# A change to a kernel

A Trainium2 kernel in raw Bass. Each change is traced through the code before it is run; then its result is given, and at the end why.

## The inputs

From the reference program:

~~~python
D_MODEL = 1024
BATCH = 1
SEQ = 512
DEPTH = 2
N_MIXERS = 2
CHUNK = 128
GMLP_WIDTH = D_MODEL
GMLP_GROUPS = 8
GMLP_GROUP_DIM = GMLP_WIDTH // GMLP_GROUPS
RWKV_HEAD = 64
RWKV_HEADS = D_MODEL // RWKV_HEAD
DECAY_LORA = 64
AAA_LORA = 64
MV_LORA = 32
GATE_LORA = 160
D_FF = 4 * D_MODEL
N_A = (DEPTH + 1) // 2
N_B = DEPTH // 2
N_VRES = max(N_B - 1, 0)
ALPHA = (2.0 * DEPTH) ** 0.25
BETA = (8.0 * DEPTH) ** -0.25
LN_EPS = 1e-5
GN_EPS = 64e-5
kernel_name = 'hybrid_gmlp_rwkv7_deepnorm_trunk'
~~~

The reference program's inputs, by name, type and shape:

~~~text
x: float32 [1, 512, 1024]
ln1_g: float32 [2, 1024]
ln1_b: float32 [2, 1024]
ln2_g: float32 [2, 1024]
ln2_b: float32 [2, 1024]
ffn_w1: float32 [2, 1024, 4096]
ffn_w2: float32 [2, 4096, 1024]
gm_w_in: float32 [1, 1024, 2048]
gm_vn_g: float32 [1, 1024]
gm_vn_b: float32 [1, 1024]
gm_ws: float32 [1, 8, 128, 128]
gm_bs: float32 [1, 8, 128]
gm_w_out: float32 [1, 1024, 1024]
rw_mu: float32 [1, 6, 1024]
rw_w_rkv: float32 [1, 3, 1024, 1024]
rw_w0: float32 [1, 1024]
rw_w1: float32 [1, 1024, 64]
rw_w2: float32 [1, 64, 1024]
rw_a0: float32 [1, 1024]
rw_a1: float32 [1, 1024, 64]
rw_a2: float32 [1, 64, 1024]
rw_g1: float32 [1, 1024, 160]
rw_g2: float32 [1, 160, 1024]
rw_k_k: float32 [1, 1024]
rw_k_a: float32 [1, 1024]
rw_r_k: float32 [1, 16, 64]
rw_gn_g: float32 [1, 1024]
rw_gn_b: float32 [1, 1024]
rw_w_o: float32 [1, 1024, 1024]
rw_v0: float32 [0, 1024]
rw_v1: float32 [0, 1024, 32]
rw_v2: float32 [0, 32, 1024]
~~~

## The kernel

This version passes the check below. Parts that the changes do not touch are left out, as marked.

~~~python
import math
from contextlib import ExitStack
import concourse.bass as bass
from concourse import mybir
P = 128
SLOTS = 4
LN_EPS = 1e-5
GN_EPS = 64e-5
BASE = 8
LEVELS = (8, 16)
Q = 32
ALU = mybir.AluOpType
# ... lines 13 to 32 left out
def trunk(nc, x, ln1_g, ln1_b, ln2_g, ln2_b, ffn_w1, ffn_w2, gm_w_in, gm_vn_g, gm_vn_b, gm_ws, gm_bs,
          gm_w_out, rw_mu, rw_w_rkv, rw_w0, rw_w1, rw_w2, rw_a0, rw_a1, rw_a2, rw_g1, rw_g2, rw_k_k,
          rw_k_a, rw_r_k, rw_gn_g, rw_gn_b, rw_w_o, out):
    _, S, D = x.shape
    depth, _, FF = ffn_w1.shape
    GROUPS = gm_ws.shape[1]
    TT, KT, FT = S // P, D // P, FF // P
    ALPHA = (2.0 * depth) ** 0.25
    HALF = D // 2
    HEADS, N = rw_r_k.shape[1:]
    LORA, GLORA = rw_w1.shape[2], rw_g1.shape[2]
    HH = HEADS // 2
# ... lines 45 to 47 left out
    assert (S, D, HALF) == (512, 1024, 512) and GROUPS == KT and HH * N == HALF
    def rows(w, c0=0):
        v = w.rearrange("(k p) n -> k p n", p=P)
        return lambda k: v[k, :, c0:c0 + D]
# ... lines 52 to 54 left out
    stream = [("v", "rows", KT, rows(gm_w_in[0], D)), ("u", "columns", KT, columns(gm_w_in[0][:, 0:D])),
              ("gm_out", "rows", KT, rows(gm_w_out[0])),
              ("up0", "columns", FT, columns(ffn_w1[0])), ("down0", "rows", FT, rows(ffn_w2[0])),
              ("key", "rows", KT, rows(rw_w_rkv[0, 1])), ("receptance", "rows", KT, rows(rw_w_rkv[0, 0])),
              ("value", "rows", KT, rows(rw_w_rkv[0, 2])), ("rw_out", "rows", KT, rows(rw_w_o[0])),
              ("up1", "columns", FT, columns(ffn_w1[1])), ("down1", "rows", FT, rows(ffn_w2[1]))]
    KIND, COUNT = {s[0]: s[1] for s in stream}, {s[0]: s[2] for s in stream}
    row_products = [s[0] for s in stream if s[1] == "rows"]
    SLABS = sum(s[2] for s in stream)
    first_slab, first_act, at, act_at = {}, {}, 0, 0
    for name, kind, count, _ in stream:
        first_slab[name] = at
        at += count
        if kind == "rows":
            first_act[name] = act_at
            act_at += count
    with ExitStack() as ctx:
        here = [(nc.sbuf_base + 31) // 32 * 32]
        def sb(name, shape, dtype=F32, at=None):
            size = 4
            for s in shape[1:]:
                size *= s
            where = here[0] if at is None else at
            if at is None:
                here[0] += (size + 31) // 32 * 32
            place[name] = where
            return nc.alloc_sbuf_tensor_at(name, shape, dtype, offset=where)
        place = {}
        def sem(name):
            return ctx.enter_context(nc.semaphore(name))
        raw = sb("raw", [P, SLOTS, D])
        w_hi = sb("w_hi", [P, SLOTS, D], F32R)
        w_lo = sb("w_lo", [P, SLOTS, D], F32R)
        a_hi = sb("a_hi", [P, SLOTS, S], F32R)
        a_lo = sb("a_lo", [P, SLOTS, S], F32R)
        PAD = 8
        xT = sb("xT", [P, KT, PAD + S])
        x_tok = sb("x_tok", [P, TT, D])
        xT_hi = sb("xT_hi", [P, KT, S], F32R)
        xT_lo = sb("xT_lo", [P, KT, S], F32R)
        big = sb("big", [P, FT, S])
        gains = sb("gains", [P, 2, D])
        ident = sb("ident", [P, P])
        relu = sb("relu", [P, 2, S])
        stats = sb("stats", [P, 2, 6])
        mean_var = sb("mean_var", [P, 2])
        std = sb("std", [P, 1])
        rstd = sb("rstd", [P, 1])
        v_tok = sb("v_tok", [P, TT, D], at=place["big"])
        uT = sb("uT", [P, KT, S], at=place["big"] + 16384)
        gatedT = sb("gatedT", [P, KT, S], at=place["big"] + 32768)
        ws_in = sb("ws_in", [P, GROUPS, P], at=place["big"] + 49152)
        wsT = sb("wsT", [P, GROUPS, P], at=place["big"] + 53248)
        bs_all = sb("bs_all", [P, GROUPS, P], at=place["big"] + 57344)
        cursor = [0, 0]
        def over(name, shape):
            size = 4
            for n in shape[1:]:
                size *= n
            where, cursor[0] = cursor[0], cursor[0] + (size + 31) // 32 * 32
            assert cursor[0] <= cursor[1], name
            return sb(name, shape, at=where)
        cursor[:] = place["big"] + (FT * S - 4 * D) * 4, place["gains"]
        k_k, k_a, r_k = (over(name, [P, D]) for name in ("k_k", "k_a", "r_k"))
        start = over("start", [P, 2, PAIRS, P])
        cursor[:] = place["relu"], place["relu"] + 4 * D
        keep_before = over("keep_before", [P, 2, P])
        keep_block = over("keep_block", [P, P])
        keep_near = over("keep_near", [P, Q])
        keep_level = [over(f"keep_level{b}", [P, Q]) for b in LEVELS]
        cumulate = over("cumulate", [P, P])
# ... lines 126 to 141 stand in the diff
        stage = over("stage", [P, 2, D])
        cursor[:] = place["xT_hi"], place["k_k"]
        early = over("early", [P, 2, 4, HALF])
        late = over("late", [P, 3, 2, HALF])
        SIG, AA, KK, RR = range(4)
        GG, VV = range(2)
        tok_ar = over("tok_ar", [P, 2, HALF])
        tok_bk = over("tok_bk", [P, 3, 2, HALF])
        A_, R_, B_, K_ = range(4)
        turned4 = over("turned4", [P, 2, PAIRS, 4, P])
        p_prev0, p_inv0, p_mid0 = (sb(name, [P, HALF], at=place["turned4"] + (PAIRS * 4 * P + m * HALF) * 4)
                                   for m, name in enumerate(("p_prev0", "p_inv0", "p_mid0")))
        kkn, scratch, k_gain = (over(name, [P, HALF]) for name in ("kkn", "scratch", "k_gain"))
        block_n = over("block_n", [P, HH, BASE])
        xs, y_square, rk, bonus_v = (over(name, [P, HALF]) for name in ("xs", "y_square", "rk", "bonus_v"))
        yc = over("yc", [P, 2, HALF])
        cursor[:] = place["raw"] + D * 4, place["x_tok"]
        gram = over("gram", [P, 2, HH, 4, P])
        B_A, B_R, K_A, K_R = range(4)
        inverse = over("inverse", [P, 2, HH, 2 * Q])
        diag, in_block, grown, grown_t, left = (over(name, [P, HH, Q]) for name in
                                                ("diag", "in_block", "grown", "grown_t", "left"))
        level_m = [over(f"level_m{b}", [P, HH, Q]) for b in LEVELS]
        block_inv = over("block_inv", [P, HH, BASE])
        terms = over("terms", [P, HH, BASE, BASE])
        spread = over("spread", [P, BASE, HH, BASE])
        us, p_mid, p_inv, p_prev = (over(name, [P, HALF]) for name in ("us", "p_mid", "p_inv", "p_prev"))
        k_rest = over("k_rest", [P, D])
        assert cursor[0] <= cursor[1] - TT * D * 4
        cursor[0] = cursor[1] - TT * D * 4
        y_tok = over("y_tok", [P, TT, D])
        yT = sb("yT", [P, KT, S], at=place["early"])
        gn = sb("gn", [P, 2, D], at=place["gains"])
        mu = sb("mu", [P, 6, KT])
        mu_rows = sb("mu_rows", [6 * KT, P])
        halves = sb("halves", [P, 2])
        select = sb("select", [P, BASE])
        decays = sb("decays", [P, 3, PAIRS, 2])
        passing = sb("passing", [P, PAIRS])
        small = sb("small", [P, 11, HH])
        SQ, NORM, RNORM, YSUM, YVAR, YSTD, YR, BONUS = range(8)
        proj = nc.dram_tensor("proj", (6, TT, P, D), F32, kind="Internal").ap()
        bank = [ctx.enter_context(nc.psum_tensor(f"bank{b}", [P, S], F32)) for b in range(8)]
        raw_in = [sem(f"raw_in{j}") for j in range(SLOTS)]
        w_hi_ready, w_lo_ready, slab_used = sem("w_hi_ready"), sem("w_lo_ready"), sem("slab_used")
        a_hi_ready, a_lo_ready = sem("a_hi_ready"), sem("a_lo_ready")
        tile_summed = sem("tile_summed")
        bank_read = sem("bank_read")
        squared = sem("squared")
# ... lines 191 to 199 left out
        lora_in, rw_in, gn_in = sem("lora_in"), sem("rw_in"), sem("gn_in")
        lora_mixed, lora_used, lora_summed, low_ready = sem("lora_mixed"), sem("lora_used"), sem("lora_summed"), sem("low_ready")
        bank_projected, proj_read = sem("bank_projected"), sem("proj_read")
# ... lines 203 to 229 left out
        CUM, HALVES, X_BANK, U_BANK, Y_BANK, LEVEL, ROWS = 4, 5, 2, 3, 7, 0, 1
# ... lines 231 to 238 left out
        def quadrant(m):
            return slice(Q * m, Q * (m + 1))
# ... lines 241 to 246 left out
        def _(sp):
            def load(name, source, i, j):
# ... lines 249 to 251 left out
                dst = raw[:, j, :]
                if KIND[name] == "columns":
                    dst = dst.rearrange("p (k c) -> p k c", c=P)
                sp.dma_start(dst, source(i * SLOTS + j)).then_inc(raw_in[j], 16)
            def load_early(t, half):
                sp.dma_start(early[:, half, :, :],
                             proj[0:4, t, :, half * HALF:(half + 1) * HALF].rearrange("u p n -> p u n")
                             ).then_inc(early_in[half], 16)
            def load_late(step):
                t, half = step // 2, step % 2
                sp.dma_start(late[:, step % 3, :, :],
                             proj[4:6, t, :, half * HALF:(half + 1) * HALF].rearrange("u p n -> p u n")
                             ).then_inc(late_in[step % 3], 16)
            for name, _, count, source in stream:
                if count == KT:
                    for i in range(count // SLOTS):
                        for j in range(SLOTS):
                            if (name, i, j) == ("v", 0, 1):
                                for t in range(TT):
                                    sp.dma_start(x_tok[:, t, :], x[0, t * P:(t + 1) * P, :]).then_inc(x_in[t], 16)
                            if (name, i, j) == ("rw_out", 0, 1):
                                for z in range(2):
                                    sp.wait_ge(stage_out[z], 16 * 5 * TT // 2)
                                load_early(0, 0)
                                load_early(0, 1)
                                for z in range(2):
                                    sp.wait_ge(stage_out[z], 16 * 6 * TT // 2)
                                for step in range(3):
                                    load_late(step)
                                for step in range(2, STEPS + 2):
                                    if step < STEPS:
                                        sp.wait_ge(tok_ready, 4 * (step - 1))
                                        sp.wait_ge(rk_ready, step - 1)
                                        load_early(step // 2, step % 2)
                                    if step > 4:
                                        sp.wait_ge(late_used, step - 4)
                                        load_late(step - 2)
                                sp.wait_ge(y_summed, STEPS - 1)
                            load(name, source, i, j)
                        if (name, i) == ("v", 0):
                            sp.dma_start(ws_in[:], gm_ws[0].rearrange("g t s -> t g s")).then_inc(ws_arrived, 16)
                            sp.dma_start(mu_rows[:], rw_mu[0].rearrange("m (k p) -> (m k) p", p=P)).then_inc(mu_in, 16)
                            sp.dma_start(bs_all[:], gm_bs.partition_broadcast(P).rearrange("p a g t -> p (a g) t")
                                         ).then_inc(bs_arrived, 16)
                            for half, vector in enumerate((gm_vn_g, gm_vn_b)):
                                sp.dma_start(gains[:, half, :], vector.partition_broadcast(P).rearrange("p a n -> p (a n)")
                                             ).then_inc(gains_in, 16)
                        if (name, i) == ("key", 0):
                            sp.wait_ge(slab_used, first_slab["key"])
                            for row, vector in ((k_k, rw_k_k), (k_a, rw_k_a),
                                                (r_k, rw_r_k.rearrange("a h n -> a (h n)"))):
                                sp.dma_start(row[:], vector.partition_broadcast(P).rearrange("p a n -> p (a n)")
                                             ).then_inc(rw_in, 16)
                            sp.wait_ge(x_ready, 2 * TT)
                            for g, vector in enumerate((rw_gn_g, rw_gn_b)):
                                sp.dma_start(gn[:, g, :], vector.partition_broadcast(P).rearrange("p a n -> p (a n)")
                                             ).then_inc(gn_in, 16)
                else:
                    for j in range(SLOTS):
                        load(name, source, 0, j)
                    if name == "down0":
# ... lines 313 to 326 stand in the diff
                            for j in range(SLOTS):
                                load(name, source, i, j)
            for t in range(TT):
                sp.wait_ge(x_ready, 3 * TT + t + 1)
                sp.dma_start(out[0, t * P:(t + 1) * P, :], x_tok[:, t, :]).then_inc(stored, 16)
            sp.wait_ge(stored, 16 * TT)
        @block.gpsimd
        def _(pool):
            nc.gpsimd.memset(ident[:], 0.0).then_inc(pool_done, 1)
            pool.wait_ge(pool_done, 1)
            nc.gpsimd.affine_select(out=ident[:], in_=ident[:], compare_op=ALU.not_equal, fill=1.0, base=0,
                                    pattern=[[-1, P]], channel_multiplier=1).then_inc(ident_ready, 1)
            def low_weights(i, j):
                pool.wait_ge(w_hi_ready, i * SLOTS + (j + 1))
                nc.gpsimd.tensor_tensor(w_lo[:, j, :], raw[:, j, :], w_hi[:, j, :].bitcast(F32),
                                        ALU.subtract).then_inc(w_lo_ready, 1)
            def low_groups(first, end):
                with pool.Fori(first, end) as i:
                    for j in range(SLOTS):
                        low_weights(i, j)
            for j in range(SLOTS):
                low_weights(0, j)
            pool.wait_ge(ws_arrived, 16)
            nc.gpsimd.affine_select(out=ws_in[:], in_=ws_in[:], compare_op=ALU.is_ge, fill=0.0, base=0,
                                    pattern=[[0, GROUPS], [-1, P]], channel_multiplier=1).then_inc(ws_masked, 1)
            low_groups(1, first_slab["key"] // SLOTS)
            pool.wait_ge(squared, FT + 2)
            done = Tally(pool_done)
            done.n = 1
            def then(instruction):
                pool.wait_ge(pool_done, done.inc(instruction))
            def keep(out, compare, pattern, base, by_partition):
                then(nc.gpsimd.affine_select(out=out, in_=out, compare_op=compare, fill=0.0, base=base,
                                             pattern=pattern, channel_multiplier=by_partition))
            then(nc.gpsimd.memset(keep_before[:], 1.0))
            keep(keep_before[:, 0, :], ALU.is_gt, [[1, P]], 0, -1)
            keep(keep_before[:, 1, :], ALU.is_ge, [[1, P]], 0, -1)
            then(nc.gpsimd.memset(keep_block[:], 1.0))
            blocks = keep_block[:].rearrange("p (m c) -> p m c", c=BASE)
            keep(blocks, ALU.is_ge, [[-BASE, P // BASE], [0, BASE]], 0, 1)
            keep(blocks, ALU.is_ge, [[BASE, P // BASE], [0, BASE]], BASE - 1, -1)
            then(nc.gpsimd.memset(keep_near[:], 1.0))
            for m in range(P // Q):
                near = keep_near[quadrant(m), :].rearrange("p (m c) -> p m c", c=BASE)
                keep(near, ALU.is_ge, [[-BASE, Q // BASE], [0, BASE]], 0, 1)
                keep(near, ALU.is_ge, [[BASE, Q // BASE], [0, BASE]], BASE - 1, -1)
            for b, level in zip(LEVELS, keep_level):
                then(nc.gpsimd.memset(level[:], 0.0))
                for m in range(P // Q):
                    odd = level[quadrant(m), :].rearrange("p (m e c) -> p m e c", e=2, c=b)[:, :, 1, :]
# ... lines 377 to 405 left out
            def scale_k(n):
                now, gain = early[:, n.half], k_a[:, n.half * HALF:(n.half + 1) * HALF]
# ... lines 408 to 419 left out
                link(2, nc.gpsimd.tensor_tensor(k_gain[:], k_gain[:], k_rest[:, n.half * HALF:(n.half + 1) * HALF],
# ... lines 421 to 423 left out
            def bonus_terms(n):
                half, col = n.half, slice(n.half * HALF, (n.half + 1) * HALF)
# ... lines 426 to 434 left out
            def finish(s):
                half, col, now = s.half, slice(s.half * HALF, (s.half + 1) * HALF), yc[:, s.i % 2, :]
# ... lines 437 to 473 left out
        def _(act):
# ... lines 475 to 480 left out
            def round_weights(i, j, n0):
# ... lines 482 to 485 left out
                nc.scalar.activation(w_hi[:, j, :], raw[:, j, :], ACT.Copy).then_inc(w_hi_ready, 1)
# ... lines 487 to 491 left out
            def row_product(name, count, source, wait_source=None, begun=0):
                n0 = first_slab[name]
                def left(i, j):
# ... lines 495 to 498 left out
                    nc.scalar.activation(a_hi[:, j, :], source(i * SLOTS + j), ACT.Copy).then_inc(a_hi_ready, 1)
# ... lines 500 to 516 left out
            def turned(times, t, rounded=False):
                for h in range(2):
                    b = 2 * t + h
                    act.wait_ge(x_turned, times * 2 * TT + b + 1)
                    dst = (xT_hi[:, 4 * h:4 * h + 4, t * P:(t + 1) * P] if rounded
                           else xT[:, 4 * h:4 * h + 4, PAD + t * P:PAD + (t + 1) * P])
                    nc.scalar.activation(dst, bank[b][:].rearrange("p (k t) -> p k t", t=P), ACT.Copy
# ... lines 524 to 547 left out
            nc.scalar.activation(a_hi[:, 0, :], xT[:, 0, PAD:], ACT.Copy).then_inc(a_hi_ready, 1)
            round_weights(0, 1, 0)
            row_product("v", KT, lambda k: xT[:, k, PAD:], begun=1)
            for t in range(TT):
                if t < TT - 1:
                    act.wait_ge(tile_summed, t + 1)
                else:
                    next_weights("v", KT)
                    act.wait_ge(slab_used, first_slab["u"])
                for h in range(2):
                    nc.scalar.activation(v_tok[:, t, h * HALF:(h + 1) * HALF], bank[2 * t + h][:], ACT.Gelu
                                         ).then_inc(v_read, 1)
            for f in range(KT):
                n0 = first_slab["u"]
                if f in (1, 2, 3, 4):
                    std_of(0, f - 1)
                ahead(f // SLOTS, f % SLOTS, n0)
                if f == KT - 1:
                    for k in range(2):
                        act.wait_ge(gated, 2 * k + 2)
                        nc.scalar.activation(a_hi[:, k, :], gatedT[:, k, :], ACT.Copy).then_inc(a_hi_ready, 1)
                act.wait_ge(slab_used, n0 + f + 1)
                nc.scalar.activation(uT[:, f, :], bank[f % SLOTS][:], ACT.Gelu).then_inc(bank_read, 1)
                if f == 3:
                    for h in range(2):
                        act.wait_ge(wsT_summed, h + 1)
                        nc.scalar.activation(wsT[:, 4 * h:4 * h + 4, :], bank[6 + h][:].rearrange("p (g t) -> p g t", t=P),
                                             ACT.Copy).then_inc(wsT_ready, 1)
                    act.wait_ge(mu_turned, 1)
                    nc.scalar.activation(mu[:].rearrange("p m k -> p (m k)"), bank[5][:, 0:6 * KT], ACT.Copy
                                         ).then_inc(mu_ready, 1)
            load_gains(1, ln1_g[0:1], ln1_b[0:1])
            row_product("gm_out", KT, lambda k: gatedT[:, k, :], lambda k: act.wait_ge(gated, 2 * k + 2), begun=2)
            finish_norm("gm_out", KT, 1, 1, True)
            def mlp(layer):
                n0 = first_slab[f"up{layer}"]
                def up_body(i, j, further=True):
                    act.wait_ge(slab_used, i * SLOTS + (n0 + j + 1))
                    if layer or not (isinstance(i, int) and i == 0 and j < 2):
                        act.wait_ge(squared, i * SLOTS + (FT * layer + j + 1))
                    nc.scalar.activation(relu[:, j % 2, :], bank[j][:], ACT.Relu).then_inc(bank_read, 1)
                    if further:
                        round_weights(i, j + SLOTS, n0)
                with act.Fori(0, FT // SLOTS - 1) as i:
                    for j in range(SLOTS):
                        up_body(i, j)
                for j in range(SLOTS):
                    up_body(FT // SLOTS - 1, j, j < AHEAD)
                    if j < 2:
                        nc.scalar.activation(a_hi[:, j, :], big[:, j, :], ACT.Copy).then_inc(a_hi_ready, 1)
                act.wait_ge(squared, FT * (layer + 1) + 2)
                row_product(f"down{layer}", FT, lambda k: big[:, k, :], begun=2)
            load_gains(2, ln2_g[0:1], ln2_b[0:1])
            mlp(0)
# ... lines 602 to 610 stand in the diff
                    act.wait_ge(stage_out[z % 2], 16 * (z // 2))
                for h in range(2):
                    nc.scalar.activation(stage[:, z % 2, h * HALF:(h + 1) * HALF], bank[2 * t + h][:], function
                                         ).then_inc(proj_read, 1)
                act.wait_ge(proj_read, 2 * z + 2)
                nc.scalar.dma_start(proj[(SIG, AA, 4 + GG, KK, RR, 4 + VV)[u], t], stage[:, z % 2, :]).then_inc(stage_out[z % 2], 16)
            def square_kk(n):
                act.wait_ge(kk_scaled, n.nth(1, 1))
                nc.scalar.activation(scratch[:], kkn[:], ACT.Square).then_inc(kk_squared, 1)
            def norm_of(n):
                act.wait_ge(ss_ready, n.nth(1, 1))
                nc.scalar.activation(small[:, NORM, :], small[:, SQ, :], ACT.Sqrt).then_inc(norm_ready, 1)
            def decays_of(n):
                prev, inv, mid = exponents(n)
                cum, halves_bank = decay_banks(n)
                act.wait_ge(lx_ready, n.nth(1, 1))
                nc.scalar.activation(decays[:, n.i % 3], bank[halves_bank][:, 0:2 * PAIRS].rearrange("p (a b) -> p a b", b=2),
                                     ACT.Exp).then_inc(exp_ready, 1)
                nc.scalar.activation(prev[:], prev[:], ACT.Exp).then_inc(exp_ready, 1)
                nc.scalar.activation(inv[:], bank[cum][:], ACT.Exp, scale=-1.0).then_inc(exp_ready, 1)
                nc.scalar.activation(mid[:], bank[cum][:], ACT.Exp).then_inc(exp_ready, 1)
            def turned_pairs(n):
                for p in range(PAIRS):
                    act.wait_ge(turned_summed, n.nth(PAIRS, p + 1))
                    nc.scalar.activation(turned4[:, n.half, p].rearrange("p a t -> p (a t)"), bank[gram_banks(n)[p]][:],
                                         ACT.Copy).then_inc(turned_ready, 1)
            products = ("key", "receptance", "value")
            def left_operand(u, k):
                act.wait_ge(x_mixed, u * KT + k + 1)
                nc.scalar.activation(a_hi[:, k % SLOTS, :], mix[:, k % SLOTS, :], ACT.Copy).then_inc(a_hi_ready, 1)
            for u, function in enumerate((ACT.Sigmoid, ACT.Sigmoid, ACT.Copy)):
                for t in range(TT):
                    if (u, t) == (2, 0):
                        left_operand(0, 0)
                    act.wait_ge(bank_projected, TT * u + t + 1)
                    projected(u, t, function)
            for u, name in enumerate(products):
                n0 = first_slab[name]
                for k in range(KT):
                    if k <= KT - SLOTS:
                        ahead(k // SLOTS, k % SLOTS, n0)
                    if k > 0:
                        left_operand(u, k)
                    if k == KT - 2:
                        ahead(1, 1, n0)
                if name == "value":
                    square_kk(Step(0))
                    norm_of(Step(0))
                for t in range(TT):
                    if t < TT - 1:
# ... lines 661 to 666 left out
                    projected(3 + u, t, ACT.Copy)
# ... lines 668 to 671 left out
            def copy_diagonal(q):
# ... lines 673 to 676 left out
                for m in range(P // Q):
                    nc.scalar.activation(diag[quadrant(m), :, :], gram[quadrant(m), q.half, :, B_A, quadrant(m)], ACT.Copy
                                         ).then_inc(diag_ready, 1)
            TOP, BOTTOM = slice(0, MID), slice(MID, P)
            def copy_xa(s):
# ... lines 682 to 685 left out
                nc.scalar.activation(xs[TOP, :], bank[X_BANK][TOP, :], ACT.Copy).then_inc(chain_copied, 1)
            def copy_ua(s):
                act.wait_ge(ua_summed, s.nth(1, 1))
                nc.scalar.activation(us[TOP, :], bank[U_BANK][TOP, :], ACT.Copy).then_inc(chain_copied, 1)
            def copy_xb(s):
                act.wait_ge(x_carried, s.nth(1, 1))
                nc.scalar.activation(xs[BOTTOM, :], bank[X_BANK][BOTTOM, :], ACT.Copy).then_inc(chain_copied, 1)
            def copy_ub(s):
                act.wait_ge(ub_summed, s.nth(1, 1))
                nc.scalar.activation(us[BOTTOM, :], bank[U_BANK][BOTTOM, :], ACT.Copy).then_inc(chain_copied, 1)
            def copy_left(q, level):
                act.wait_ge(level_summed, q.nth(6, 2 * level + 1))
                nc.scalar.activation(left[:].rearrange("p h c -> p (h c)"), bank[LEVEL][:, 0:HH * Q], ACT.Copy
                                     ).then_inc(left_ready, 1)
            def copy_corner(q):
# ... lines 701 to 704 left out
                for m in (0, 2):
                    nc.scalar.activation(inverse[quadrant(m), q.half, :, Q:2 * Q],
                                         bank[LEVEL][quadrant(m), HH * Q:].rearrange("p (h c) -> p h c", c=Q), ACT.Copy
# ... lines 708 to 713 left out
            def scale_y(s):
                act.wait_ge(yr_ready, s.nth(1, 1))
                for h in range(HH):
                    now = of_head(yc[:, s.i % 2, :], h)
                    last = nc.scalar.activation(now, now, ACT.Copy, scale=small[:, YR, h:h + 1])
                last.then_inc(y_scaled, 1)
            def scale_bonus(s):
# ... lines 721 to 724 left out
                for h in range(HH):
                    last = nc.scalar.activation(of_head(bonus_v, h), of_head(late[:, s.i % 3, VV, :], h), ACT.Copy,
                                                scale=small[:, BONUS + s.i % 4, h:h + 1])
                last.then_inc(bonus_scaled, 1)
            def pass_state(s):
# ... lines 730 to 733 left out
                for p in range(PAIRS):
                    for e in range(2):
                        own = slice(e * N, (e + 1) * N)
                        last = nc.scalar.activation(start[own, s.half, p, own], bank[ROWS][own, p * N:(p + 1) * N],
                                                    ACT.Copy, scale=passing[own, p:p + 1])
# ... lines 739 to 778 left out
            def turned_y(t, h):
                act.wait_ge(y_turned[h], t + 1)
                nc.scalar.activation(yT[:, 4 * h:4 * h + 4, t * P:(t + 1) * P],
                                     bank[TURN_BANK[2 * t + h]][:].rearrange("p (k t) -> p k t", t=P), ACT.Copy
# ... lines 783 to 797 left out
            def left_y(k):
                nc.scalar.activation(a_hi[:, k % SLOTS, :], yT[:, k, :], ACT.Copy).then_inc(a_hi_ready, 1)
# ... lines 800 to 825 left out
        def _(dve):
# ... lines 827 to 846 left out
            def normalise(y, var_before, result, between=None):
                for h in range(2):
                    last = done.inc(nc.vector.bn_stats(stats[:, h, :], y[:, h * HALF:(h + 1) * HALF]))
# ... lines 850 to 861 left out
            def residual_norm(name, which, times, split=True):
                dve.wait_ge(gains_in, 32 * (which + 2))
                product = row_products.index(name)
                for t in range(TT):
# ... lines 866 to 869 left out
                    for h in range(2):
                        y = x_tok[:, t, h * HALF:(h + 1) * HALF]
# ... lines 872 to 882 left out
            def low_x(t, times):
                for h in range(2):
                    k = slice(4 * h, 4 * h + 4)
# ... lines 886 to 890 left out
            def split_x(t, times):
                dve.wait_ge(xT_ready, times * 2 * TT + 2 * (t + 1))
                here = slice(t * P, (t + 1) * P)
                src = xT[:, :, PAD + t * P:PAD + (t + 1) * P]
                then(nc.vector.tensor_copy(xT_hi[:, :, here], src))
                for h in range(2):
                    k = slice(4 * h, 4 * h + 4)
# ... lines 898 to 948 left out
            def mix_into(dst, k, m):
                return nc.vector.scalar_tensor_tensor(dst, xxT[:, k, :], mu[:, m, k:k + 1], xT[:, k, PAD:],
                                                      ALU.mult, ALU.add)
            for k in range(KT):
                dve.wait_ge(xT_ready, 3 * 2 * TT - (1 if k < KT // 2 else 0))
                then(nc.vector.tensor_tensor(xxT[:, k, :], xT[:, k, PAD - 1:PAD - 1 + S], xT[:, k, PAD:],
# ... lines 955 to 957 left out
                for m, which in enumerate((W_MIX, A_MIX, G_MIX)):
                    mix_into(lora_mix[:, k % 2, m, :], k, which).then_inc(lora_mixed, 1)
            then(nc.vector.memset(low_w[LORA:LORA + 1, :], 1.0))
            nc.vector.memset(low_a[LORA:LORA + 1, :], 1.0).then_inc(ones_ready, 1)
            for u, (name, which) in enumerate((("key", K_MIX), ("receptance", R_MIX), ("value", V_MIX))):
# ... lines 963 to 985 left out
            def scale_kk(n):
                dve.wait_ge(early_in[n.half], n.loaded())
                nc.vector.tensor_tensor(kkn[:], early[:, n.half, KK, :], k_k[:, n.half * HALF:(n.half + 1) * HALF],
# ... lines 989 to 1079 left out
            def invert_blocks(q):
                dve.wait_ge(replicated, q.nth(1, 1))
                block_rows = bank[ROWS][:].rearrange("p (j h c) -> p h j c", j=BASE, h=HH)
                for c in range(1, BASE):
                    link(q, 2 * c + 1, nc.vector.tensor_tensor(terms[:, :, c, 0:c], block_inv[:, :, 0:c],
                                                               block_rows[:, :, 0:c, c], ALU.mult))
                    link(q, 2 * c + 2, nc.vector.tensor_reduce(block_inv[:, :, c:c + 1], terms[:, :, c, 0:c + 1],
# ... lines 1087 to 1142 left out
            for c in range(BASE):
                here = select[:, c:c + 1].broadcast_to([P, HH])
                then(nc.vector.tensor_copy(terms[:, :, c, c], here))
# ... lines 1146 to 1154 left out
            half, col = last_step.half, slice(last_step.half * HALF, (last_step.half + 1) * HALF)
# ... lines 1156 to 1175 left out
        def _(pe):
# ... lines 1177 to 1179 left out
            def row_tile(j, t, start, stop):
                tok = slice(t * P, (t + 1) * P)
                for a, ws in ((a_hi, (w_hi, w_lo)), (a_lo, (w_hi,))):
                    for w in ws:
                        for h in range(2):
                            last = nc.tensor.matmul(bank[2 * t + h][:], a[:, j, tok], w[:, j, h * HALF:(h + 1) * HALF],
# ... lines 1186 to 1225 left out
            def column_slab(i, j, n0, tokens=slice(0, S), used=True):
                pe.wait_ge(w_hi_ready, i * SLOTS + (n0 + j + 1))
                pe.wait_ge(w_lo_ready, i * SLOTS + (n0 + j + 1))
                for k in range(KT):
                    col = slice(k * P, (k + 1) * P)
                    dst = bank[j][:, tokens]
                    nc.tensor.matmul(dst, w_hi[:, j, col], xT_hi[:, k, tokens], start=k == 0, stop=False)
                    nc.tensor.matmul(dst, w_hi[:, j, col], xT_lo[:, k, tokens], start=False, stop=False)
                    last = nc.tensor.matmul(dst, w_lo[:, j, col], xT_hi[:, k, tokens], start=False,
# ... lines 1235 to 1253 left out
                pe.wait_ge(v_ready, TT)
                pe.wait_ge(wsT_ready, 2)
                pe.wait_ge(mu_ready, 1)
                if g >= 4:
                    pe.wait_ge(gated, 2 * (g - 4) + 1)
                for c in range(TT):
                    last = nc.tensor.matmul(bank[4 + g % 4][:, c * P:(c + 1) * P], v_tok[:, c, g * P:(g + 1) * P],
                                            wsT[:, g, :], start=True, stop=True)
                last.then_inc(mixed, 1)
            for f in range(KT):
                if f < 4:
                    pe.wait_ge(v_read, f + 1)
                else:
                    pe.wait_ge(bank_read, f - 3)
                column_slab(f // SLOTS, f % SLOTS, first_slab["u"])
                if f == 2:
                    pe.wait_ge(v_read, 2 * TT)
                    pe.wait_ge(ws_masked, 1)
                    for h in range(2):
                        for g in range(4):
                            last = nc.tensor.transpose(bank[6 + h][:, g * P:(g + 1) * P], ws_in[:, 4 * h + g, :], ident[:])
                        last.then_inc(wsT_summed, 1)
                    pe.wait_ge(mu_in, 16)
                    nc.tensor.transpose(bank[5][:, 0:6 * KT], mu_rows[:], ident[0:6 * KT, 0:6 * KT]).then_inc(mu_turned, 1)
                if f >= KT // 2:
                    for g in (2 * f - KT, 2 * f - KT + 1):
                        mix_tokens(g)
            def gelu_or_gate_read(t):
                if t < 2:
                    pe.wait_ge(bank_read, KT - 4 + 2 * t + 2)
                else:
                    pe.wait_ge(gated, 2 * (GROUPS - 8 + 2 * t + 1) + 1)
            row_product("gm_out", KT, 0, split_turns=True, bank_free=gelu_or_gate_read)
            def mlp(layer, norms, splits, up_before, turning):
                n0 = first_slab[f"up{layer}"]
                pe.wait_ge(xT_split, splits + TT)
                for f in range(SLOTS):
                    column_slab(0, f, n0, slice(0, 2 * P), False)
                    if f in (1, 2):
                        turn_x(norms, f + 1)
                pe.wait_ge(xT_split, splits + 2 * TT)
                for f in range(SLOTS):
                    column_slab(0, f, n0, slice(2 * P, S))
                with pe.Fori(1, FT // SLOTS) as i:
                    for j in range(SLOTS):
                        pe.wait_ge(bank_read, i * SLOTS + (up_before + j - SLOTS + 1))
                        column_slab(i, j, n0)
                def relu_read(t):
                    if t < 2:
                        pe.wait_ge(bank_read, up_before + FT - 4 + 2 * t + 2)
# ... lines 1304 to 1316 stand in the diff
                else:
# ... lines 1318 to 1335 stand in the diff
                sig = early[:, n.half, SIG, :]
                cum, halves_bank = decay_banks(n)
                pe.wait_ge(early_in[n.half], n.loaded())
                if n.i:
                    pe.wait_ge(gram_ready, n.nth(HH, 0))
                nc.tensor.matmul(bank[cum][:], cumulate[:], sig, start=True, stop=True)
                for p in range(PAIRS):
                    last = nc.tensor.matmul(bank[halves_bank][:, 2 * p:2 * p + 2], sig[:, p * P:(p + 1) * P],
                                            halves[:], start=True, stop=True)
                last.then_inc(cum_summed, 1)
            def turn_ab(n):
                pe.wait_ge(tok_ready, n.nth(4, 2))
                for p in range(PAIRS):
                    c = slice(p * P, (p + 1) * P)
                    for a, source in ((A_, tok_ar[:, A_, c]), (B_, tok_bk[:, n.i % 3, 0, c])):
                        nc.tensor.transpose(bank[gram_banks(n)[p]][:, a * P:(a + 1) * P], source, ident[:])
            def turn_rk(n):
                pe.wait_ge(tok_ready, n.nth(4, 4))
                for p in range(PAIRS):
                    c = slice(p * P, (p + 1) * P)
                    for a, source in ((R_, tok_ar[:, R_, c]), (K_, tok_bk[:, n.i % 3, 1, c])):
                        last = nc.tensor.transpose(bank[gram_banks(n)[p]][:, a * P:(a + 1) * P], source, ident[:])
                    last.then_inc(turned_summed, 1)
            def interactions(n, g):
                for p in range(PAIRS):
                    for e in range(2):
                        b = p // 2 * 2 + e
                        if g:
                            pe.wait_ge(gram_ready, n.nth(HH, b + 1))
                        else:
                            pe.wait_ge(turned_ready, n.nth(PAIRS, max(b, p) + 1))
                        r = slice(e * N, (e + 1) * N)
                        last = nc.tensor.matmul(bank[gram_banks(n)[b]][:, p % 2 * 2 * P:(p % 2 + 1) * 2 * P],
                                                turned4[r, n.half, p, (B_, K_)[g], :],
                                                turned4[r, n.half, p, 0:2, :].rearrange("p a t -> p (a t)"),
                                                start=True, stop=True)
                        if p % 2:
                            last.then_inc(gram_summed, 1)
            first_step = Step(0)
            def within_value(t, j):
                if (t, j) == (1, 0):
                    pe.wait_ge(masks_ready, 1)
                    pe.wait_ge(proj_read, 8 * 5 + 2)
                    log_decays(first_step)
                if (t, j) == (2, 1):
                    pe.wait_ge(proj_read, 8 * 5 + 4)
                    turn_ab(first_step)
                if (t, j) == (2, 3):
                    turn_rk(first_step)
                if (t, j) == (3, 1):
# ... lines 1386 to 1388 left out
            for u, name in enumerate(("key", "receptance", "value")):
                row_product(name, KT, None, lambda t: pe.wait_ge(proj_read, 8 * (u + 2) + 2 * t + 2),
# ... lines 1391 to 1430 left out
            TOP, BOTTOM = slice(0, MID), slice(MID, P)
# ... lines 1432 to 1465 left out
            def state_change(s):
# ... lines 1467 to 1469 left out
                for h in range(HH):
                    p, e = h // 2, h % 2
                    own = slice(e * N, (e + 1) * N)
                    nc.tensor.matmul(bank[ROWS][own, p * N:(p + 1) * N], ident[own, own], start[own, s.half, p, own],
                                     start=p == 0, stop=False, skip_group_check=True)
                for h in range(HH):
                    p, e = h // 2, h % 2
                    dst = bank[ROWS][e * N:(e + 1) * N, p * N:(p + 1) * N]
                    nc.tensor.matmul(dst, head(tok_bk[:, s.i % 3, 0, :], h), head(us, h), start=False, stop=False,
                                     skip_group_check=True)
                    last = nc.tensor.matmul(dst, head(tok_bk[:, s.i % 3, 1, :], h), head(late[:, s.i % 3, VV, :], h),
# ... lines 1481 to 1527 left out
            pe.wait_ge(proj_read, 8 * 6)
# ... lines 1529 to 1569 left out
_INS = ["x", "ln1_g", "ln1_b", "ln2_g", "ln2_b", "ffn_w1", "ffn_w2", "gm_w_in", "gm_vn_g", "gm_vn_b", "gm_ws",
        "gm_bs", "gm_w_out", "rw_mu", "rw_w_rkv", "rw_w0", "rw_w1", "rw_w2", "rw_a0", "rw_a1", "rw_a2", "rw_g1",
        "rw_g2", "rw_k_k", "rw_k_a", "rw_r_k", "rw_gn_g", "rw_gn_b", "rw_w_o"]
def kernel(**inputs):
# ... lines 1574 to 1578 left out
    for name in _INS:
        a = np.ascontiguousarray(inputs[name])
        arrays[f"in_{name}"] = a
        args.append(nc.dram_tensor(f"in_{name}", a.shape, mybir.dt.from_np(a.dtype), kind="ExternalInput").ap())
    out = nc.dram_tensor("out_0", inputs["x"].shape, F32, kind="ExternalOutput").ap()
# ... lines 1584 to 1586 left out
~~~

## The check

Each version is built for the chip and then run in the instruction-level simulator with its race detector on. The run must end, and the outputs must be finite and agree with the reference within bounds. A version can fail by a data race, a semaphore race, a deadlock, NaN or inf, wrong values, a read of memory that it has not written, or a refusal by the build. The simulator fills memory that was never written with NaN and refuses most reads of bytes that still belong to an earlier tile.

## Change 1, to the kernel above

~~~diff
--- before.py
+++ after.py
@@ -126,16 +126,19 @@
         cursor[:] = place["xT_hi"], place["k_k"]
         lw1 = over("lw1", [P, KT, LORA])
         la1 = over("la1", [P, KT, LORA])
-        lg1 = over("lg1", [P, KT, GLORA])
+        REST = GLORA - P
+        COPIES = P // REST
+        lg1 = over("lg1", [P, KT, P])
+        lg1b = over("lg1b", [P, KT, COPIES, REST])
         lw2 = over("lw2", [LORA + 1, D])
         la2 = over("la2", [LORA + 1, D])
         lg2 = over("lg2", [P, D])
-        lg2b = over("lg2b", [GLORA - P, D])
+        lg2b = over("lg2b", [P, D])
         assert cursor[0] <= place["big"]
         low_w = over("low_w", [LORA + 1, S])
         low_a = over("low_a", [LORA + 1, S])
         low_g = over("low_g", [P, S])
-        low_gb = over("low_gb", [GLORA - P, S])
+        low_gb = over("low_gb", [P, S])
         xxT = over("xxT", [P, KT, S])
         lora_mix = over("lora_mix", [P, 2, 3, S])
         mix = over("mix", [P, SLOTS, S])
@@ -313,14 +316,17 @@
                         sp.wait_ge(slab_used, first_slab["down0"])
                         small_loads = ((lw1[:], rw_w1[0].rearrange("(k p) n -> p k n", p=P)),
                                        (la1[:], rw_a1[0].rearrange("(k p) n -> p k n", p=P)),
-                                       (lg1[:], rw_g1[0].rearrange("(k p) n -> p k n", p=P)),
+                                       (lg1[:], rw_g1[0, :, 0:P].rearrange("(k p) n -> p k n", p=P)),
                                        (lw2[0:LORA, :], rw_w2[0]), (lw2[LORA:LORA + 1, :], rw_w0),
                                        (la2[0:LORA, :], rw_a2[0]), (la2[LORA:LORA + 1, :], rw_a0),
-                                       (lg2[:], rw_g2[0, 0:P]), (lg2b[:], rw_g2[0, P:GLORA]))
+                                       (lg2[:], rw_g2[0, 0:P]),
+                                       *((lg1b[:, :, c, :], rw_g1[0, :, P:GLORA].rearrange("(k p) n -> p k n", p=P))
+                                         for c in range(COPIES)),
+                                       *((lg2b[c * REST:(c + 1) * REST, :], rw_g2[0, P:GLORA]) for c in range(COPIES)))
                         for i in range(1, count // SLOTS):
                             for j in range(SLOTS):
                                 load(name, source, i, j)
-                            for dst, small_source in small_loads[2 * (i - 1):2 * i]:
+                            for dst, small_source in small_loads[3 * (i - 1):3 * i]:
                                 sp.dma_start(dst, small_source).then_inc(lora_in, 16)
                     else:
                         with sp.Fori(1, count // SLOTS) as i:
@@ -602,9 +608,9 @@
             finish_norm("down0", FT, 2, 2)
             act.wait_ge(lora_summed, 1)
             nc.scalar.activation(low_w[0:LORA, :], bank[4][0:LORA, :], ACT.Tanh).then_inc(low_ready, 1)
-            nc.scalar.activation(low_a[0:LORA, :], bank[5][0:LORA, :], ACT.Copy).then_inc(low_ready, 1)
+            nc.scalar.activation(low_a[0:LORA, :], bank[5][P - LORA:P, :], ACT.Copy).then_inc(low_ready, 1)
             nc.scalar.activation(low_g[:], bank[6][:], ACT.Sigmoid).then_inc(low_ready, 1)
-            nc.scalar.activation(low_gb[:], bank[7][0:GLORA - P, :], ACT.Sigmoid).then_inc(low_ready, 1)
+            nc.scalar.activation(low_gb[:], bank[7][:], ACT.Sigmoid).then_inc(low_ready, 1)
             def projected(u, t, function, weights=None):
                 z = u * TT + t
                 if z >= 2:
@@ -1304,13 +1310,14 @@
                 row_product(f"down{layer}", FT, turning, first_tiles=(2, 3, 0, 1), bank_free=relu_read)
             mlp(0, 0, 2 * TT, KT, 1)
             pe.wait_ge(xT_ready, 3 * 2 * TT)
-            pe.wait_ge(lora_in, 16 * 9)
+            pe.wait_ge(lora_in, 16 * (8 + 2 * COPIES))
             for k in range(KT):
-                for m, products in enumerate((((4, lw1[:, k, :]),), ((5, la1[:, k, :]),),
-                                              ((6, lg1[:, k, 0:P]), (7, lg1[:, k, P:GLORA])))):
+                for m, products in enumerate((((4, lw1[:, k, :], slice(0, LORA)),), ((5, la1[:, k, :], slice(P - LORA, P)),),
+                                              ((6, lg1[:, k, :], slice(0, P)),
+                                               (7, lg1b[:, k, :, :].rearrange("p c n -> p (c n)"), slice(0, P))))):
                     pe.wait_ge(lora_mixed, 3 * k + m + 1)
-                    for b, w in products:
-                        last = nc.tensor.matmul(bank[b][0:w.shape[1], :], w, lora_mix[:, k % 2, m, :],
+                    for b, w, out_rows in products:
+                        last = nc.tensor.matmul(bank[b][out_rows, :], w, lora_mix[:, k % 2, m, :],
                                                 start=k == 0, stop=k == KT - 1)
                 if k < KT - 1:
                     last.then_inc(lora_used, 1)
@@ -1318,18 +1325,27 @@
                     last.then_inc(lora_summed, 1)
             pe.wait_ge(ones_ready, 1)
             pe.wait_ge(low_ready, 1)
-            for u, terms in enumerate((((low_w, lw2),), ((low_a, la2),), ((low_g, lg2), (low_gb, lg2b)))):
+            def projection(u, a, w, b, rows, start, stop):
+                t, h = b // 2, b % 2
+                return nc.tensor.matmul(bank[b][:], a[rows, t * P:(t + 1) * P], w[rows, h * HALF:(h + 1) * HALF],
+                                        start=start, stop=stop)
+            for u, (a, w) in enumerate(((low_w, lw2), (low_a, la2))):
                 for t in range(TT):
                     if (u, t) == (0, 2):
                         pe.wait_ge(low_ready, 4)
-                    for h in range(2):
+                    for b in (2 * t, 2 * t + 1):
                         if u:
-                            pe.wait_ge(proj_read, 8 * (u - 1) + 2 * t + h + 1)
-                        for n, (a, w) in enumerate(terms):
-                            last = nc.tensor.matmul(bank[2 * t + h][:], a[:, t * P:(t + 1) * P],
-                                                    w[:, h * HALF:(h + 1) * HALF], start=n == 0,
-                                                    stop=n == len(terms) - 1)
+                            pe.wait_ge(proj_read, b + 1)
+                        last = projection(u, a, w, b, slice(0, LORA + 1), True, True)
                     last.then_inc(bank_projected, 1)
+            for t in range(0, TT, 2):
+                for b in range(2 * t, 2 * t + COPIES):
+                    pe.wait_ge(proj_read, 8 + b + 1)
+                    projection(2, low_g, lg2, b, slice(0, P), True, False)
+                for c in range(COPIES):
+                    last = projection(2, low_gb, lg2b, 2 * t + c, slice(c * REST, (c + 1) * REST), False, True)
+                    if c % 2:
+                        last.then_inc(bank_projected, 1)
             def head(ap, h):
                 return ap[:, h * N:(h + 1) * N]
             def log_decays(n):
~~~

### Trace

1. The hunks, in order.
 - Allocation: REST = 160 - 128 = 32, COPIES = 4. `lg1` becomes [128, 8, 128], `lg1b` [128, 8, 4, 32] is new, `lg2b` and `low_gb` take 128 partitions. Everything after `lg1` in that overlay shifts.
 - sp loads: `lg1` takes columns 0 to 127; four copies each for `lg1b` and `lg2b`; slice stride 2 becomes 3; semaphore `lora_in`.
 - ACT: `low_a` is read from bank 5 rows 64 to 127; `low_gb` from all of bank 7.
 - PE LoRA: wait 16 * 16; `la1` output on rows 64 to 127 of bank 5; `lg1b` fills bank 7.
 - PE projections: u = 0 and 1 keep their form; the gate runs two token tiles at a time over four banks, with K = 32 tails; `proj_read`, `bank_projected`.

2. Does the overlay still fit? Bytes from `xT_hi`: lw1 2048, la1 4096, lg1 8192, lg1b 12288, lw2 16384, la2 20480, lg2 24576, lg2b 28672 (running ends). `place["big"]` lies 16384 + 16384 = 32768 on, so the first assert holds. Then low_w 30720, low_a 32768, low_g 34816, low_gb 36864, xxT 53248, lora_mix 65536, mix 73728, stage 81920. The limit `place["k_k"]` is 32768 + (16384 - 4096) * 4 = 81920. The assert is `<=`, so the overlay fits with zero bytes left.

3. Do the loads land on bytes still in use? They now reach 28672, still inside `xT_hi`/`xT_lo`. `sp.wait_ge(slab_used, first_slab["down0"])` puts them after the `up0` products, which read `xT_hi` and `xT_lo`. Down0 takes its operands from `big` through `a_hi`/`a_lo`. The extra 3072 bytes belong to the same dead `xT_lo`.

4. Do the low and mix buffers collide with `big`? low_g and low_gb now sit at `big` 0 to 4096, xxT at 4096 to 20480, stage at 40960 to 49152. low_g and low_gb are written after `lora_summed`, xxT after `xT_ready` near 24, which needs the norm over down0's sums. Every slab of `big` has been consumed by then. `k_k` starts at 49152, where stage ends.

5. Does the shift expose the later overlay, which is not moved? It holds early 0 to 16384, late to 28672, tok_ar to 32768, tok_bk to 45056, turned4 to 61440, kkn to 63488, scratch to 65536, k_gain to 67584, block_n to 67840, xs to 69888, y_square to 71936, rk to 73984, bonus_v to 76032, yc to 80128.
 - Early lies on lw1 through lw2. Its load waits for ten stage stores on each slot, z = 0 to 19, which includes the gate at z = 8 to 11. Late lies on la2, lg2 and lg2b and waits for all twelve per slot.
 - tok_ar and tok_bk for step 0 now lie on low_w, low_a, low_g and low_gb. Their producer follows `early_in`, hence the gate stores, hence PE's reads.
 - turned4 half 0 covers xxT k = 4 to 7; before, it covered the tail including k = 7. kkn and scratch formerly touched mix slots 0 and 1 and now touch only lora_mix, dead since `lora_summed`.
 - k_gain formerly covered parts of mix slots 1 and 2, last filled for k = 5 and 6. It now covers slot 0, last filled for k = 4, an earlier use.

6. And rk? Its old bytes, 71936 to 73984, lay in stage slot 0 (70656 to 74752). They now lie on mix slot 3 and the first 256 bytes of stage slot 0. Pool's waits for rk are left out. An order that protected the old slot-0 bytes through z = 22 also protects the new ones, because the final mix slot 3 (k = 7) is consumed before the value sums that z = 22 stores. y_square moves off stage onto mix slots 2 and 3, which is earlier still. yc now touches stage slot 0 as well as slot 1; `finish` works on scan output, behind the late loads that wait for both slots. No newly exposed live range appears.

7. Load count: eight plain entries (lw1, la1, lg1, lw2, w0, la2, a0, lg2) plus 4 + 4 make 16. For i = 1 to 7 the stride-3 slices take entries 0-2, 3-5, up to 15 at i = 6, and none at i = 7. PE waits for 16 * (8 + 8) = 256, the full total, so no partial count on the shared semaphore is relied on. Shapes: `lg1b[:, :, c, :]` is [128, 8, 32], and so is its rearranged source; `lg2b[32c:32c+32]` is [32, 1024]. All rows of both buffers are written.

8. LoRA products. `la1[:, k, :]` is [128, 64] and the output is 64 rows from partition 64, column tile 64. The Trainium skill's TensorE page takes the column tile from the output's start partition, at 0, 32, 64 or 96. `state_change` does the same with a 128-row operand and e = 1. The group starts at k = 0 and ends at k = 7, alone in its bank. `lg1b` flattens contiguously to [128, 128], so bank 7 row 32c + n repeats gate unit 128 + n for every c.

9. Is the ACT read from partition 64 to partition 0 legal? `low_a[0:LORA, :]` from `bank[5][P - LORA:P, :]` has 64 channels, with starts 64 and 0. Operands carry their own start addresses, and the partitions come from dim 0 of each; both starts are quadrant-aligned. Row 64 of `low_a` still comes from the memset, behind `ones_ready`. Bank 5 rows 64 to 127 are written, and rows 0 to 63 are no longer read.

10. u = 0 and 1: t = 0 writes banks 0 and 1 after `low_ready` 1, and (0, 2) waits for 4 before banks 4 to 7 are overwritten. For u = 1, `b + 1` equals the old 2t + h + 1. Increments are one per t, eight in all.

11. Gate, first trip t = 0: waits for `proj_read` 9, 10, 11, 12, four full matmuls into banks 0 to 3 with start and no stop, then c = 0 to 3: rows 32c to 32c + 31 of low_gb and lg2b into bank c, start False, stop True. Token tile b // 2 and half b % 2 match. c = 1 posts `bank_projected` 9 once banks 0 and 1 are whole, c = 3 posts 10. Trip t = 2 waits for 13 to 16, covers banks 4 to 7 and posts 11 and 12. ACT awaits 9 to 12.

12. Can PE and ACT block each other here? The greatest wait, 16, is ACT's u = 1 reads, which need only `bank_projected` 8, already posted. ACT's `left_operand(0, 0)` before (2, 0) waits on DVE's mix, not on gate sums. The key product's `proj_read` 18 and up is met by the gate reads.

13. Do the K = 32 matmuls collide in PSUM? Four distinct row tiles write four distinct banks, which the TensorE page describes as the concurrent form, row 96 included. Each tail follows a full-array matmul into the same bank; it shares row groups with it, and the Trainium skill states that MATMULs start and complete in program order. `state_change` likewise mixes 64-row and 128-row matmuls in a bank. The first matmul sets the written bits on all 128 partitions, so the tail adds. An increment on c = 1 covers c = 0. Operands share start partition 32c.

14. Weighing. Counts, shapes and lifetimes close; the sum is the same 160 terms plus no duplicates, since each bank takes one copy. The riskiest new access is the row-tiled tail reading `low_gb` and `lg2b` at 32c, closed by `low_gb` being written on all 128 rows before `pe.wait_ge(low_ready, 4)` and by the full `lora_in` wait. The residue is the shifted overlay against waits that are left out, and any builder rule on partition 96. A pass is forecast.

Verdict before the run: it passes the check (chance of passing: 87 in 100).

### Result

The version passed the check.

## Why change 1 passed

A near version failed with a semaphore race:

~~~text
SemaphoreRace: PE (I-5900) waits for semaphore $136 lora_in >= 240, which can be met by SP (I-282) (incremented it to 80), SP (I-283) (incremented it to 96), SP (I-292) (incremented it to 112), SP (I-293) (incremented it to 128), SP (I-294) (incremented it to 144), SP (I-303) (incremented it to 160), SP (I-304) (incremented it to 176), SP (I-305) (incremented it to 192), SP (I-314) (incremented it to 208), SP (I-315) (incremented it to 224), SP (I-316) (incremented it to 240) and also by SP (I-283) (incremented it to 96), SP (I-292) (incremented it to 112), SP (I-293) (incremented it to 128), SP (I-294) (incremented it to 144), SP (I-303) (incremented it to 160), SP (I-304) (incremented it t [cut]
~~~

From that version to this one:

~~~diff
--- before.py
+++ after.py
@@ -1311,5 +1311,5 @@
             mlp(0, 0, 2 * TT, KT, 1)
             pe.wait_ge(xT_ready, 3 * 2 * TT)
-            pe.wait_ge(lora_in, 16 * (7 + 2 * COPIES))
+            pe.wait_ge(lora_in, 16 * (8 + 2 * COPIES))
             for k in range(KT):
                 for m, products in enumerate((((4, lw1[:, k, :], slice(0, LORA)),), ((5, la1[:, k, :], slice(P - LORA, P)),),
~~~

The change raises the small loads on `lora_in` from nine to 16: eight plain entries (`lw1`, `la1`, `lg1`, `lw2`, `rw_w0`, `la2`, `rw_a0`, `lg2`), four copies into `lg1b` and four into `lg2b`. Each adds 16, so the total is 256. The line that keeps this right is `pe.wait_ge(lora_in, 16 * (8 + 2 * COPIES))`, which with `COPIES` 4 equals 256 and can be met only when every load has landed.

The near version waited with `7 + 2 * COPIES`, that is 240. Its message says PE's wait for `lora_in >= 240` "can be met by" one set of SP increments "and also by" another; the second list printed starts without the increment labelled I-282. Any 15 of the 16 loads reach 240, so the count alone does not say which one is missing.

The rule is in the message and the Trainium skill's DMA page: without a wait between them, the writes of two DMAs are not ordered with one another, and an intermediate value of a shared semaphore does not tell which bytes have landed. The kernel before the change had nine loads and waited for `16 * 9`, again the whole total. The slices `small_loads[3 * (i - 1):3 * i]` issue all 16 by `i` = 6. The chip outcome is not run.

The trace in hindsight. The forecast was right. Step 7 decided it: it counted 16 entries against 256 and noted that "no partial count on the shared semaphore is relied on", which is the exact point where the near version broke.

The recount gives the same 81920 bytes for the end of `stage` and for `k_k`, and the same gate waits of 9 to 12 and 13 to 16.

Step 6 rested on Pool's left-out waits for `rk`. Step 9's shifted partition read rested on operands having their own starts. The pass settles both for the build and simulator, along with the row-96 tails, but not for a chip.

To carry over. When a change adds DMA loads to a semaphore that several DMAs share, recount every load actually issued and check that the consumer's wait counts each load that is ordered neither after the wait nor after the loads it counts, since a wait that is one such load short can be met while one load is still in flight.
